# A change to a kernel

A Trainium2 kernel in raw Bass. Each change is traced through the code before it is run; then its result is given, and at the end why.

## The inputs

From the reference program:

~~~python
D_MODEL = 1024
BATCH = 1
SEQ = 512
DEPTH = 2
A_HEADS = 4
A_NOPE = 64
A_ROPE = 32
A_V = 64
Q_LORA = 192
KV_LORA = 128
ROPE_THETA = 10000.0
B_HEADS = 4
B_DIM = 64
DILATED_PATTERNS = ((128, 1), (512, 4), (2048, 16))
DIL_BLOCK = 128
C_HEADS = 4
C_DIM = 64
IDX_HEADS = 8
IDX_DIM = 32
IDX_TOPK_MAX = 256
D_HEADS = 4
D_QK = 32
D_V = 64
BRANCH_WIDTH = 256
MIX_WIDTH = 4 * BRANCH_WIDTH
NUM_BUCKETS = 32
MAX_DISTANCE = 2048
BIAS_HEADS = B_HEADS + C_HEADS + D_HEADS
Q_BLOCK = 128
NEG_INF = -1e30
EPS = 1e-6
SPLIT_SIZES = (
    Q_LORA, KV_LORA, A_ROPE, BRANCH_WIDTH,
    BRANCH_WIDTH, BRANCH_WIDTH, BRANCH_WIDTH, BRANCH_WIDTH,
    BRANCH_WIDTH, BRANCH_WIDTH, BRANCH_WIDTH, IDX_HEADS * IDX_DIM, IDX_DIM, IDX_HEADS, BRANCH_WIDTH,
    2 * D_HEADS * D_QK, 2 * D_HEADS * D_QK, D_HEADS * D_V, BRANCH_WIDTH,
)
IN_COLS = sum(SPLIT_SIZES)
kernel_name = "hybrid_mla_dilated_dsa_diff_parallel_heads"
_drawn_inputs = setup_inputs
def setup_inputs(seed: int = 0) -> dict:
    key = jax.random.key(seed)
    ks = jax.random.split(key, 12)
    nrm = jax.random.normal
    return {
        "x": nrm(ks[0], (BATCH, SEQ, D_MODEL), jnp.float32),
        "w_in": nrm(ks[1], (DEPTH, D_MODEL, IN_COLS), jnp.float32) * D_MODEL ** -0.5,
        "w_out": nrm(ks[2], (DEPTH, MIX_WIDTH, D_MODEL), jnp.float32) * MIX_WIDTH ** -0.5,
        "norm_pre": 1.0 + 0.05 * nrm(ks[3], (DEPTH, D_MODEL), jnp.float32),
        "norm_post": 1.0 + 0.05 * nrm(ks[4], (DEPTH, D_MODEL), jnp.float32),
        "mla_q_norm": 1.0 + 0.05 * nrm(ks[5], (DEPTH, Q_LORA), jnp.float32),
        "mla_kv_norm": 1.0 + 0.05 * nrm(ks[6], (DEPTH, KV_LORA), jnp.float32),
        "mla_w_uq": nrm(ks[7], (DEPTH, Q_LORA, A_HEADS * (A_NOPE + A_ROPE)), jnp.float32) * Q_LORA ** -0.5,
        "mla_w_ukv": nrm(ks[8], (DEPTH, KV_LORA, A_HEADS * (A_NOPE + A_V)), jnp.float32) * KV_LORA ** -0.5,
        "diff_lambda": 0.1 * nrm(ks[9], (DEPTH, 4, D_QK), jnp.float32),
        "diff_subln": 1.0 + 0.05 * nrm(ks[10], (DEPTH, D_V), jnp.float32),
        "rel_bias": 0.5 * nrm(ks[11], (NUM_BUCKETS, BIAS_HEADS), jnp.float32),
    }
def setup_inputs(seed=0):
    import zlib
    import numpy as np
    out = dict(_drawn_inputs(seed))
    spreads = {}
    factors = {'mla_q_norm': 3.823}
    for name, (base, spread) in spreads.items():
        noise = np.random.default_rng([zlib.crc32(name.encode()), seed]).standard_normal(out[name].shape)
        drawn = base * np.exp(spread * noise) if base else spread * noise
        out[name] = jnp.asarray(drawn.astype(out[name].dtype))
    for name, factor in factors.items():
        out[name] = (out[name] * factor).astype(out[name].dtype)
    return out
~~~

## The kernel

This version passes the check below. Parts that the changes do not touch are left out, as marked.

~~~python
from contextlib import ExitStack
import numpy as np
import concourse.bass as bass
from concourse import mybir
F32 = mybir.dt.float32
F32R = mybir.dt.float32r
ALU = mybir.AluOpType
ACT = mybir.ActivationFunctionType
AX_X = mybir.AxisListType.X
P = 128
DEPTH, SEQ, DM = 2, 512, 1024
NB = SEQ // P
KC = DM // P
HD = 64
HEADS = 4
A_QK, A_ROPE, QL, KVL = 96, 32, 192, 128
IDXH, DQK = 8, 32
TOPK = 128
NEG = -1e30
MARK = -3.0e38
EPS = 1e-6
BUCKETS = 32
TABLE_W = SEQ + P
OFF = {}
_at = 0
for _n, _w in (("cq", 192), ("ckv", 128), ("kr", 32), ("ga", 256), ("bq", 256), ("bk", 256), ("bv", 256),
               ("gb", 256), ("cqq", 256), ("ck", 256), ("cv", 256), ("qi", 256), ("ki", 32), ("wi", 8),
               ("gc", 256), ("dq", 256), ("dk", 256), ("dv", 256), ("gd", 256)):
    OFF[_n] = _at
    _at += _w
IN_COLS = _at
GROUPS = [
    ("cv", [(OFF["cv"], 256), (OFF["wi"], 8)], True),
    ("cq", [(OFF["cq"], 192), (OFF["kr"], 32), (OFF["ki"], 32)], False),
    ("qi", [(OFF["qi"], 256)], False),
    ("dq", [(OFF["dq"], 256)], False),
    ("dk", [(OFF["dk"], 256)], False),
    ("dv", [(OFF["dv"], 256)], True),
    ("gd", [(OFF["gd"], 256)], False),
    ("gb", [(OFF["gb"], 256)], False),
    ("ckv", [(OFF["ckv"], 128)], False),
    ("bq", [(OFF["bq"], 256)], False),
    ("bk", [(OFF["bk"], 256)], False),
    ("cqq", [(OFF["cqq"], 256)], False),
    ("ck", [(OFF["ck"], 256)], False),
    ("bv", [(OFF["bv"], 256)], True),
    ("gc", [(OFF["gc"], 256)], False),
    ("ga", [(OFF["ga"], 256)], False),
]
NGI = len(GROUPS)
NGO = 4
NG = NGI + NGO
GO_W = DM // NGO
GW = 264
GI = {g[0]: i for i, g in enumerate(GROUPS)}
WIDTH = [sum(w for _, w in g[1]) for g in GROUPS] + [GO_W] * NGO
SLOTS = 3
SEL_BLOCKS = (3, 2, 1)
N_CONSTS = 12
TOPK_ROUNDS = 3 * TOPK // 8
BRANCHES = "DBCA"
JOBS = [(b, h) for b in BRANCHES for h in range(HEADS)]
NJ = len(JOBS)
MAPS = [2 if b == "D" else 1 for b, _ in JOBS]
WID = [P * (q + 1) for q in range(NB)]
POFF = [P * q * (q + 1) // 2 for q in range(NB)]
PACK = POFF[-1] + WID[-1]
TOFF = [sum(P * (NB - k) for k in range(kb)) for kb in range(NB)]
HEAD_UNITS = [("u", 0), ("u", 1), ("unit", "cv", 0), ("u", 2), ("unit", "cv", 1), ("unit", "cv", 2), ("u", 3),
              ("unit", "cv", 3)]
FIRST_START = [("hmean", 0), ("hmean", 1), ("hnorm", 0), ("hmean", 2), ("hnorm", 1), HEAD_UNITS[0], ("hnorm", 2),
               ("hmean", 3), HEAD_UNITS[1], ("hnorm", 3)] + HEAD_UNITS[2:]
NEXT_START = [("hnorm", 0), ("hmean", 1)], [("hnorm", 1), ("hmean", 2), HEAD_UNITS[0]], \
    [("hmean", 3), HEAD_UNITS[1], ("hnorm", 2), HEAD_UNITS[2], ("hnorm", 3)] + HEAD_UNITS[3:]
def layer_steps():
    feat = lambda g: [("unit", g, 0), ("unit", g, 1)]
    tok = lambda g: [("unit", g, tb) for tb in range(NB)]
    rounds = [0]
    def topk(n):
        a = rounds[0]
        rounds[0] = min(a + n, TOPK_ROUNDS)
        return [("topk", a, rounds[0])] if rounds[0] > a else []
    st = HEAD_UNITS + feat("cq") + feat("qi")
    for i, unit in enumerate((("dq", 0), ("dq", 1), ("dk", 0), ("dk", 1))):
        st += [("unit", *unit), ("idx", 2 * i), ("idx", 2 * i + 1)]
    for unit in tok("dv"):
        st += [unit] + topk(2)
    for unit in feat("gd"):
        st += [unit] + topk(4)
    extra = {0: feat("gb"), 1: [("unit", "ckv", 0)], 2: feat("bq"), 3: feat("bk"), 4: feat("cqq"), 5: feat("ck"),
             6: tok("bv"), 7: feat("gc"), 8: [("unit", "ga", 0)], 9: [("unit", "ga", 1)],
             10: [("aup", 0), ("aup", 1)], 11: [("aup", 2), ("aup", 3)]}
    for j in range(NJ + 2):
        n = MAPS[j] * NB if j < NJ else 0
        ex = extra.get(j, [])
        half = (len(ex) + 1) // 2
        if n:
            st += [("scores", j, 0, 3)]
        if 0 < j <= NJ:
            st += [("norm", j - 1)]
        st += topk(1)
        st += ex[:half]
        if 0 < j <= NJ:
            st += [("turn", j - 1, 0), ("turn", j - 1, 1)]
        if n:
            st += [("scores", j, 3, min(6, n))]
        if j - 3 in (1, 3):
            st += [("dnorm", (j - 3) // 2)]
        st += topk(2) + ex[half:] + topk(2)
        if j >= 2:
            st += [("pv", j - 2)]
            if j - 2 in (1, 3):
                st += [("dsquares", (j - 2) // 2)]
        if 0 < j <= NJ:
            st += [("turn", j - 1, 2), ("turn", j - 1, 3)]
        if n > 6:
            st += [("scores", j, 6, n)]
        if j == 0:
            st += topk(1)
        st += {5: [("fill", 8)], 6: [("fill", 9)], 7: [("fill", 10)], 8: [("squares_a",), ("fill", 11)],
               9: [("aup_head",)]}.get(j, [])
        st += [("mix", k) for k in {11: (6, 7), 12: (2, 3), 13: (4,), 14: (5,), 16: (0,)}.get(j, ())]
    st += [("mix", 1)]
    assert rounds[0] == TOPK_ROUNDS
    return st
STEPS = layer_steps()
def sequence():
    seq = [(0, s) for s in FIRST_START]
    for l in range(DEPTH):
        seq += [(l, s) for s in STEPS[len(HEAD_UNITS):]] + [(l, ("y01",))]
        more = ([("hmean", 0)], *NEXT_START) if l + 1 < DEPTH else [()] * NB
        for tb in range(NB):
            seq += [(l, ("y", tb)), (l, ("hupdate", tb))] + [(l + 1, s) for s in more[tb]]
    return seq
SEQUENCE = sequence()
def units_of(step):
    k = step[0]
    if k == "u":
        return ["dve", "dve"]
    if k == "unit":
        if step[1] in ("cv", "dv", "bv", "ckv"):
            return ["act"]
        return ["act"] if step[1:] == ("cq", 0) else ["dve"]
    if k == "dnorm":
        return ["dve"]
    if k == "aup_head":
        return ["dve", "dve"]
    if k == "aup":
        return ["dve", "act", "act", "act"]
    return []
def highs_of(step):
    if step[0] == "u":
        return [True, True]
    if step[0] == "unit":
        return [units_of(step) == ["dve"]]
    return [False] * len(units_of(step))
UNIT_AT, UNIT_READER, UNIT_HIGH = {}, [], []
for _s in STEPS:
# ... lines 159 to 161 left out
NU = len(UNIT_READER)
def emptied(n, who):
    full, rest = divmod(n + 1, NU)
    return full * UNIT_READER.count(who) + UNIT_READER[:rest].count(who)
def highs(n):
    full, rest = divmod(n + 1, NU)
    return full * UNIT_HIGH.count(True) + UNIT_HIGH[:rest].count(True)
ROOTS = [(l, s) for l, s in SEQUENCE if s[0] in ("hmean", "dsquares", "aup_head", "y")]
ROOT_AT = {r: i for i, r in enumerate(ROOTS)}
def y_count(l, c, tb):
    return l * NGO * NB + (c * NB + tb + 1 if c < 2 else 2 * NB + 2 * tb + c - 1)
NS_IDX = IDXH * (NB - 1)
NSJ = NB * sum(MAPS)
S_AT = [NB * sum(MAPS[:j]) for j in range(NJ + 1)]
NS = NS_IDX + NSJ
STACKED = [("qi", 0), ("qi", 1), ("dq", 0), ("dq", 1), ("dk", 0), ("dk", 1)]
STACK_DMAS = 12
MIX_ORDER = [6, 7, 2, 3, 4, 5, 0, 1]
def probs_buffers(j):
    return [2 * (j % 2), 2 * (j % 2) + 1] if JOBS[j][0] == "D" else [j % 4]
def last_user(j):
    mine = set(probs_buffers(j))
    for i in range(j - 1, -1, -1):
        if mine & set(probs_buffers(i)):
            return i
    return None
def group_ended_by(step):
    if step[0] != "unit":
        return None
    _, cols, token = GROUPS[GI[step[1]]]
    last = NB - 1 if token else (sum(w for _, w in cols) + P - 1) // P - 1
    return GI[step[1]] if step[2] == last else None
LAST_UNIT = [UNIT_AT[s] for g in range(NGI) for s in STEPS if group_ended_by(s) == g]
def trunk(nc, x, w_in, w_out, norm_pre, norm_post, mla_q_norm, mla_kv_norm, mla_w_uq, mla_w_ukv,
          diff_lambda, diff_subln, rel_bias, onehot, headrows, rope_cc, rope_ss, ident_in, out):
    lam_init = [0.8 - 0.6 * float(np.exp(-0.3 * l)) for l in range(DEPTH)]
    h_dram = nc.dram_tensor("h_dram", [SEQ, DM], F32, kind="Internal").ap()
    strips_dram = nc.dram_tensor("strips_dram", [13, P, SEQ], F32, kind="Internal").ap()
    table_dram = nc.dram_tensor("table_dram", [13, TABLE_W], F32, kind="Internal").ap()
    with ExitStack() as ctx:
# ... lines 202 to 204 left out
        def room(name, nbytes):
            arena[name] = top[0]
            top[0] += (nbytes + 31) // 32 * 32
            assert top[0] <= nc.sbuf_usable_end, (name, top[0] - nc.sbuf_usable_end)
        def at(name, room_name, shape, dt, skip=0):
            return nc.alloc_sbuf_tensor_at(name, shape, dt, offset=arena[room_name] + skip)
        KB = 1024
        room("raw", SLOTS * KC * GW * 4)
        room("high", SLOTS * KC * GW * 4)
        room("uT", 32 * KB)
        room("gate", 16 * KB)
        for i in range(4):
            room(f"probs{i}", PACK * 4)
# ... lines 218 to 224 left out
        room("select", (PACK - P) * 4)
        room("kidx", 2 * KB)
        room("strips", 8 * KB)
        room("mask", 2 * KB)
# ... lines 229 to 231 left out
        room("small", 4 * KB)
        w_raw = at("w_raw", "raw", [P, SLOTS, KC, GW], F32)
        w_low = at("w_low", "raw", [P, SLOTS, KC, GW], F32R)
        w_high = at("w_high", "high", [P, SLOTS, KC, GW], F32R)
        uT = at("uT", "uT", [P, 2, KC, SEQ], F32R)
        mix = at("mix", "uT", [P, 2, KC, SEQ], F32R)
        gate = at("gate", "gate", [P, KC, SEQ], F32)
        probs = [at(f"probs{i}", f"probs{i}", [P, PACK], F32) for i in range(4)]
        turned = [at(f"turned{i}", f"turned{i}", [P, PACK], F32) for i in range(2)]
        values = [at(f"values{i}", f"values{i}", [P, NB, HEADS * HD], F32) for i in range(2)]
        hX = at("hX", "X", [P, NB, DM], F32)
        qidx = at("qidx", "X", [P, IDXH, SEQ], F32R)
        dqk = [at(f"dqk{c}", "YX"[c], [P, 2, 4, SEQ], F32R) for c in range(2)]
        cqk = at("cqk", "X", [P, 2, 2, 2, SEQ], F32R)
        bqk = at("bqk", "Y", [P, 2, 2, 2, SEQ], F32R)
        aqk = at("aqk", "Y", [P, 2, HEADS, SEQ], F32)
        yg = at("yg", "Y", [P, NB, DM], F32)
        staging = at("staging", "staging", [P, 2, 2, SEQ], F32R)
        tokq = [at(f"tokq{i}", "staging", [P, HEADS, A_QK], F32, skip=1536 * i) for i in range(2)]
        tokk = [at(f"tokk{i}", "staging", [P, HEADS, A_QK], F32, skip=3072 + 1536 * i) for i in range(2)]
        ropet = at("ropet", "staging", [P, HEADS, A_ROPE], F32, skip=6144)
        kr = at("kr", "staging", [P, NB, A_ROPE], F32, skip=6656)
        kr2 = at("kr2", "staging", [P, NB, A_ROPE], F32, skip=7168)
        krx = at("krx", "staging", [P, NB, A_ROPE], F32, skip=7680)
        odsq = at("odsq", "staging", [P, NB, 2, HD], F32)
        sq = at("sq", "staging", [P, 3, SEQ], F32)
        od = at("od", "staging", [P, NB, 2, HD], F32, skip=2 * KB)
        tanh = at("tanh", "kidx", [P, SEQ], F32)
        select = at("select", "select", [P, PACK - P], F32)
        kidx = at("kidx", "kidx", [P, SEQ], F32R)
        strips = at("strips", "strips", [P, HEADS, SEQ], F32)
        mask = at("mask", "mask", [P, SEQ], F32)
        latq = at("latq", "latent", [P, 2, SEQ], F32)
        wuq = at("wuq", "wuq", [P, 2, HEADS * A_QK], F32)
        wukv = at("wukv", "wukv", [P, HEADS * P], F32)
        latkv = at("latkv", "latent", [P, SEQ], F32, skip=4 * KB)
        u = [at(f"u{i}", f"probs{i}", [P, DM], F32) for i in range(2)]
        waste = at("waste", "probs2", [P, DM], F32)
        gpre = at("gpre", "turned0", [P, DM], F32)
        gpost = at("gpost", "turned1", [P, DM], F32)
        u_in = [hX[:, t, :] for t in range(NB)]
        hot = at("hot", "Y", [34, TABLE_W], F32)
        heads13 = at("heads13", "Y", [34, 13], F32, skip=3 * KB)
        table = at("table", "Y", [13, TABLE_W], F32, skip=4 * KB)
        lamin = at("lamin", "Y", [P, DEPTH, 4, DQK], F32, skip=8 * KB)
        lampr = at("lampr", "Y", [P, DEPTH, 2, DQK], F32, skip=10 * KB)
        tiny_at = [arena["small"]]
        def tiny(name, shape):
            n = (4 * int(np.prod(shape[1:])) + 31) // 32 * 32
            t = nc.alloc_sbuf_tensor_at(name, shape, F32, offset=tiny_at[0])
            tiny_at[0] += n
            assert tiny_at[0] <= top[0]
            return t
        ident = tiny("ident", [P, P])
        cc = tiny("cc", [P, NB, A_ROPE])
# ... lines 287 to 305 left out
        bank = ctx.enter_context(nc.psum_tensor("bank", [P, 8, 512], F32))
        WORK, SCORE, TURN, PV = 0, 2, 5, 7
        def sem(name):
            return ctx.enter_context(nc.semaphore(name))
# ... lines 310 to 321 left out
        u_ready = sem("u_ready")
        unit_ready, high_written = sem("unit_ready"), sem("high_written")
        emptied_by = {"act": sem("emptied_by_act"), "dve": sem("emptied_by_dve")}
        stack_loaded = [sem(f"stack_loaded{i}") for i in range(len(STACKED))]
        scores_ready, relu_done, index_added = sem("scores_ready"), sem("relu_done"), sem("index_added")
# ... lines 327 to 336 left out
        def wait_unit_emptied(eng, n):
            who = UNIT_READER[n % NU]
            eng.wait_ge(emptied_by[who], emptied(n, who))
        def wait_w_loaded(eng, g):
            eng.wait_ge(w_loaded[g % SLOTS], 16 * sum(len(GROUPS[i % NG][1]) if i % NG < NGI else 1
                                                      for i in range(g % SLOTS, g + 1, SLOTS)))
        def wait_w_used(eng, g):
            l, i = divmod(g, NG)
            if i < NGI:
                eng.wait_ge(unit_ready, l * NU + LAST_UNIT[i] + 1)
            else:
                eng.wait_ge(y_ready, y_count(l, i - NGI, NB - 1))
        def jobs_scored(l, j):
            return l * NSJ + S_AT[j + 1]
        def wait_gated(eng, l, k):
            if k >= 6:
                eng.wait_ge(emptied_by["dve"], emptied(l * NU + UNIT_AT[("dnorm", k - 6)], "dve"))
            else:
                j = {2: 5, 3: 7, 4: 9, 5: 11, 0: 13, 1: 15}[k]
                eng.wait_ge(pv_emptied, l * NJ + j + 1)
# ... lines 357 to 359 left out
        def _(sp):
# ... lines 361 to 378 left out
            def spread(row, n):
                return bass.AP(tensor=row.tensor, offset=row.offset, ap=[[0, P], [1, n]])
# ... lines 381 to 403 left out
            STRIP_ROW = {"B": 0, "C": 4, "D": 8}
            for l, step in SEQUENCE:
# ... lines 406 to 413 left out
                    def load_strip(dst, row):
                        return sp.dma_start(dst, strips_dram[row])
                    load_strip(mask[:], 12).then_inc(mask_loaded, 16)
                if step[0] == "unit" and step[1:] in STACKED:
# ... lines 418 to 423 left out
                    if c == 1 and name != "qi":
                        sp.wait_ge(scores_ready, l * NS + NS_IDX // (2 if name == "dq" else 1))
                    parts = (0, 1, 0) if name == "dk" else (0, 0, 1)
                    for r in range(3):
# ... lines 428 to 481 left out
            def low(g):
                if g >= DEPTH * NG:
                    return
                pool.wait_ge(w_high_done, g + 1)
                w = WIDTH[g % NG]
                s = g % SLOTS
                nc.gpsimd.tensor_tensor(w_low[:, s, :, 0:w], w_raw[:, s, :, 0:w], w_high[:, s, :, 0:w].bitcast(F32),
                                        ALU.subtract).then_inc(w_low_done, 1)
            def root(r):
                pool.wait_ge(means_ready, r + 1)
                nc.gpsimd.tensor_tensor(roots[:, r, :], means[:, r % 2, :], minus_half[:], ALU.pow
                                        ).then_inc(roots_ready, 1)
# ... lines 494 to 521 left out
        def _(act):
            steps = [0]
            def after(ins):
                steps[0] += 1
                ins.then_inc(scalar_step, 1)
                act.wait_ge(scalar_step, steps[0])
            relus = [0]
            def high(g):
                if g >= DEPTH * NG:
                    return
                wait_w_loaded(act, g)
                w = WIDTH[g % NG]
                nc.scalar.activation(w_high[:, g % SLOTS, :, 0:w], w_raw[:, g % SLOTS, :, 0:w], ACT.Copy
                                     ).then_inc(w_high_done, 1)
            squared = {squares_summed: 0, y_squared: 0}
            def waste_free(done):
                for what, n in squared.items():
                    if n:
                        act.wait_ge(what, n)
                squared[done] += 1
            def square_h(l, tb):
                waste_free(squares_summed)
                if l == 0:
                    act.wait_ge(h_loaded[tb], 16)
                else:
                    act.wait_ge(h_updated, (l - 1) * NB + tb + 1)
                src = u_in[tb] if l == 0 else hX[:, tb, :]
                nc.scalar.activation(waste[:], src, ACT.Square, accum_out=sumsq[:, tb:tb + 1]
                                     ).then_inc(squares_summed, 1)
            def square_y(l, tb, half):
                waste_free(y_squared)
                act.wait_ge(y_ready, y_count(l, 2 * half + 1, tb))
                nc.scalar.activation(waste[:, 0:512], bank[:, 2 * tb + half, :], ACT.Square,
                                     accum_out=ysq[:, tb, half:half + 1]).then_inc(y_squared, 1)
            def high_u(l, tb):
                for half in range(2):
                    n = l * NU + UNIT_AT[("u", tb)] + half
                    act.wait_ge(unit_ready, n + 1)
                    nc.scalar.activation(uT[:, 0, 4 * half:4 * half + 4, tb * P:(tb + 1) * P],
                                         bank[:, WORK + n % 2, :].rearrange("p (k t) -> p k t", k=4),
                                         ACT.Copy).then_inc(high_written, 1)
            for l, step in SEQUENCE:
                kind = step[0]
                if kind == "hmean":
                    square_h(l, step[1])
                if (l, step) == (0, ("hmean", 2)):
                    high(0)
                if step == ("hmean", 3):
                    high(l * NG + 1)
                if kind == "u":
                    high_u(l, step[1])
                if (l, step) == (0, ("unit", "qi", 0)):
                    act.wait_ge(lam_dots, 1)
                    nc.scalar.activation(lamdot[:].rearrange("p l e -> p (l e)"),
                                         lamdot[:].rearrange("p l e -> p (l e)"), ACT.Exp).then_inc(lam_exp, 1)
                if kind == "unit":
                    name, c = step[1:]
                    n = l * NU + UNIT_AT[step]
                    b = bank[:, WORK + n % 2, :]
                    scale = {"qi": 1 / 16, "dq": DQK ** -0.5, "cqq": HD ** -0.5, "bq": HD ** -0.5}.get(name, 1.0)
                    if step[1:] in STACKED:
                        s = STACKED.index(step[1:])
                        if s >= 2:
                            act.wait_ge(stack_loaded[s - 2], 16 * STACK_DMAS * (l + 1))
                    if name in ("bv",):
                        act.wait_ge(pv_ready, l * NJ + 4)
                    if name in ("bq", "bk"):
                        act.wait_ge(scores_ready, l * NS + NS_IDX + S_AT[2])
                    if name in ("cqq", "ck"):
                        act.wait_ge(scores_ready, l * NS + NS_IDX + S_AT[4])
                    if name[0] == "g" and n > 0:
                        act.wait_ge(emptied_by["dve"], emptied(n - 1, "dve"))
                    act.wait_ge(unit_ready, n + 1)
                    if name in ("cv", "dv", "bv"):
                        v = values[1] if name == "cv" else values[0]
                        if name == "cv":
                            nc.scalar.activation(wi[:, c, :], b[:, 256:264], ACT.Copy)
                        nc.scalar.activation(v[:, c, :], b[:, 0:256], ACT.Copy).then_inc(emptied_by["act"], 1)
                    elif step[1:] == ("cq", 0):
                        nc.scalar.activation(latq[:, 0, :], b, ACT.Copy).then_inc(emptied_by["act"], 1)
                    elif step[1:] == ("cq", 1):
                        nc.scalar.activation(latq[0:96, 1, :], b[0:96, :], ACT.Copy)
                        nc.scalar.activation(kidx[64:96, :], b[96:128, :], ACT.Copy)
                        nc.scalar.activation(kidx[0:32, :], b[96:128, :], ACT.Copy).then_inc(high_written, 1)
                    elif name == "ckv":
                        nc.scalar.activation(latkv[:], b, ACT.Copy).then_inc(emptied_by["act"], 1)
                    elif name[0] == "g":
                        nc.scalar.activation(tanh[:], b, ACT.Tanh, scale=0.5).then_inc(high_written, 1)
                    else:
                        if step[1:] in STACKED:
                            dst = staging[:, STACKED.index(step[1:]) % 2, 0, :]
                        else:
                            qk = cqk if name[0] == "c" else bqk
                            dst = qk[:, int(name[1] == "k"), 0, c, :]
                        nc.scalar.activation(dst, b, ACT.Copy, scale=scale).then_inc(high_written, 1)
                g = group_ended_by(step)
                if g is not None:
                    high(l * NG + g + 2)
                if kind == "idx":
                    for q in SEL_BLOCKS:
                        n = l * NS + step[1] * 3 + SEL_BLOCKS.index(q)
                        act.wait_ge(scores_ready, n + 1)
                        if relus[0] >= 4:
                            act.wait_ge(index_added, relus[0] - 3)
                        nc.scalar.activation(probs[relus[0] % 4][:, 0:WID[q]],
                                             bank[:, SCORE + n % 3, 0:WID[q]], ACT.Relu).then_inc(relu_done, 1)
                        relus[0] += 1
                if kind == "scores":
                    j = step[1]
                    for i in range(step[2], step[3]):
                        m, q = divmod(i, NB)
                        act.wait_ge(shifted, l * NSJ + S_AT[j] + i + 1)
                        pr = probs[probs_buffers(j)[m]][:, POFF[q]:POFF[q] + WID[q]]
                        nc.scalar.activation(pr, pr, ACT.Exp, bias=negmax[:, j % 4, m, q:q + 1], scale=-1.0,
                                             accum_out=sums[:, j % 4, m, q:q + 1]).then_inc(exp_done, 1)
                if kind == "turn":
                    j, kb = step[1:]
                    jj = l * NJ + j
                    if kb == 0 and jj >= 2:
                        act.wait_ge(pv_ready, jj - 1)
                    if kb == 0 and j == 0 and l > 0:
                        act.wait_ge(u_ready, (l + 1) * NB)
                    t = jj * NB + kb
                    w = P * (NB - kb)
                    act.wait_ge(turn_ready, t + 1)
                    nc.scalar.activation(turned[j % 2][:, TOFF[kb]:TOFF[kb] + w], bank[:, TURN + t % 2, 0:w],
                                         ACT.Copy).then_inc(turn_emptied, 1)
                if kind == "squares_a":
                    act.wait_ge(emptied_by["dve"], emptied(l * NU + UNIT_AT[("dnorm", 1)], "dve"))
                    wait_unit_emptied(act, l * NU + UNIT_AT[("unit", "ckv", 0)])
                    nc.scalar.activation(sq[:, 0, :], latq[:, 0, :], ACT.Square)
                    nc.scalar.activation(sq[0:64, 1, :], latq[0:64, 1, :], ACT.Square)
                    nc.scalar.activation(sq[:, 2, :], latkv[:], ACT.Square).then_inc(lat_squared, 1)
                if kind == "aup":
                    tb = step[1]
                    n = l * NU + UNIT_AT[step]
                    r = ROOT_AT[l, ("aup_head",)]
                    if tb == 0:
                        act.wait_ge(roots_ready, r + 1)
# ... lines 661 to 666 left out
                    nc.scalar.activation(tokk[tb % 2][:, :, 0:HD], kv[:, :, 0, :], ACT.Copy,
                                         scale=roots[:, r, 4 + tb:5 + tb])
                    nc.scalar.activation(tokk[tb % 2][:, :, HD:A_QK],
                                         kr[:, tb, :].unsqueeze(1).to_broadcast([P, HEADS, A_ROPE]), ACT.Copy)
                    nc.scalar.activation(values[0][:, tb, :].rearrange("p (h d) -> p h d", h=HEADS),
                                         kv[:, :, 1, :], ACT.Copy,
                                         scale=roots[:, r, 4 + tb:5 + tb]).then_inc(emptied_by["act"], 1)
                    for i in range(2):
                        act.wait_ge(unit_ready, n + 3 + i)
                        nc.scalar.activation(aqk[0:A_QK, i, :, tb * P:(tb + 1) * P],
                                             bank[0:A_QK, WORK + (n + 2 + i) % 2, :].rearrange(
                                                 "p (h t) -> p h t", h=HEADS),
                                             ACT.Copy).then_inc(emptied_by["act"], 1)
                if kind == "mix":
                    k = step[1]
                    wait_gated(act, l, k)
                    nc.scalar.activation(mix[:, 0, k, :], gate[:, k, :], ACT.Copy).then_inc(mix_high, 1)
                if kind == "y01":
                    high(l * NG + NGI + 2)
# ... lines 686 to 692 left out
        def _(dve):
            steps = [0]
            def after(ins):
                steps[0] += 1
                ins.then_inc(vector_step, 1)
                dve.wait_ge(vector_step, steps[0])
            relus = [0]
            def mean_h(l, tb):
                r = ROOT_AT[l, ("hmean", tb)]
                dve.wait_ge(squares_summed, l * NB + tb + 1)
                if r >= 2:
                    dve.wait_ge(roots_ready, r - 1)
                nc.vector.tensor_scalar(means[:, r % 2, 0:1], sumsq[:, tb:tb + 1], 1.0 / DM, EPS, ALU.mult, ALU.add
                                        ).then_inc(means_ready, 1)
            def norm_h(l, tb):
                r = ROOT_AT[l, ("hmean", tb)]
                n = l * NU + UNIT_AT[("u", tb)]
                dve.wait_ge(roots_ready, r + 1)
                if tb == 0:
                    dve.wait_ge(gpre_loaded, 16 * (l + 1))
                if tb >= 2:
                    dve.wait_ge(unit_ready, l * NU + UNIT_AT[("u", tb - 2)] + 2)
                src = u_in[tb] if l == 0 else hX[:, tb, :]
                nc.vector.scalar_tensor_tensor(u[tb % 2][:], src, roots[:, r, 0:1], gpre[:], ALU.mult, ALU.mult
                                               ).then_inc(u_ready, 1)
            def low_u(l, tb):
                for half in range(2):
                    n = l * NU + UNIT_AT[("u", tb)] + half
                    dve.wait_ge(high_written, highs(n))
                    ks, ts = slice(4 * half, 4 * half + 4), slice(tb * P, (tb + 1) * P)
                    nc.vector.tensor_tensor(uT[:, 1, ks, ts], bank[:, WORK + n % 2, :].rearrange("p (k t) -> p k t", k=4),
                                            uT[:, 0, ks, ts].bitcast(F32), ALU.subtract).then_inc(emptied_by["dve"], 1)
            after(nc.vector.memset(means[:], 1.0))
            def lambda_dots():
                pair = lamin[:].rearrange("p l (e t) d -> p l e t d", t=2)
                after(nc.vector.tensor_tensor(lampr[:], pair[:, :, :, 0, :], pair[:, :, :, 1, :], ALU.mult))
                nc.vector.tensor_reduce(lamdot[:], lampr[:], AX_X, ALU.add).then_inc(lam_dots, 1)
            def lambdas():
                dve.wait_ge(lam_exp, 1)
                after(nc.vector.tensor_tensor(neglam[:], lamdot[:, :, 1], lamdot[:, :, 0], ALU.subtract))
                for l in range(DEPTH):
                    after(nc.vector.tensor_scalar(neglam[:, l:l + 1], neglam[:, l:l + 1], -lam_init[l], None, ALU.add))
                    after(nc.vector.tensor_scalar(subln[:, l:l + 1], subln[:, l:l + 1], 0.5 * (1.0 - lam_init[l]), None,
                                                  ALU.mult))
            def select_round(r):
                q = SEL_BLOCKS[r // 16]
                row = select[:, POFF[q] - P:POFF[q] - P + WID[q]]
                after(nc.vector.max(best[:], row))
                after(nc.vector.match_replace(row, best[:], row, MARK))
            def normalise(l, j):
# ... lines 743 to 745 left out
                if MAPS[j] == 2:
# ... lines 747 to 749 left out
                    for q in range(NB):
                        sl = slice(POFF[q], POFF[q] + WID[q])
                        ins = nc.vector.scalar_tensor_tensor(probs[bufs[0]][:, sl], probs[bufs[1]][:, sl],
                                                             coef[:, i, q:q + 1], probs[bufs[0]][:, sl],
                                                             ALU.mult, ALU.add)
                else:
                    after(nc.vector.reciprocal(inv[:, i, 0], sums[:, i, 0]))
# ... lines 757 to 761 left out
            for l, step in SEQUENCE:
                kind = step[0]
                if kind == "hmean":
                    mean_h(l, step[1])
                if kind == "hnorm":
                    norm_h(l, step[1])
                if kind == "u":
                    low_u(l, step[1])
                if (l, step) == (0, ("unit", "cq", 1)):
                    dve.wait_ge(table_ready, 1)
                    nc.vector.tensor_copy(table[:, 0:512], bank[0:13, SCORE, :])
                    nc.vector.tensor_copy(table[:, 512:TABLE_W], bank[0:13, SCORE + 1, 0:TABLE_W - 512]
                                          ).then_inc(table_copied, 1)
                    dve.wait_ge(consts_loaded, 16 * N_CONSTS)
                    lambda_dots()
                if (l, step) == (0, ("unit", "qi", 1)):
                    lambdas()
                if kind == "unit" and UNIT_READER[UNIT_AT[step]] == "dve":
                    name, c = step[1:]
                    n = l * NU + UNIT_AT[step]
                    b = bank[:, WORK + n % 2, :]
                    scale = {"qi": 1 / 16, "dq": DQK ** -0.5, "cqq": HD ** -0.5, "bq": HD ** -0.5}.get(name, 1.0)
                    dve.wait_ge(high_written, highs(n))
                    if name == "cq":
                        ins = nc.vector.tensor_tensor(kidx[32:64, :], b[96:128, :], kidx[0:32, :].bitcast(F32),
                                                      ALU.subtract)
                    elif name[0] == "g":
                        k = 2 * "abcd".index(name[1]) + c
                        ins = nc.vector.scalar_tensor_tensor(gate[:, k, :], tanh[:], 1.0, b, ALU.add, ALU.mult)
                    else:
                        if step[1:] in STACKED:
                            s = STACKED.index(step[1:])
                            hi, lo = staging[:, s % 2, 0, :], staging[:, s % 2, 1, :]
                        else:
                            qk = cqk if name[0] == "c" else bqk
                            hi, lo = (qk[:, int(name[1] == "k"), part, c, :] for part in range(2))
                        ins = nc.vector.scalar_tensor_tensor(lo, b, scale, hi.bitcast(F32), ALU.mult, ALU.subtract)
                    ins.then_inc(emptied_by["dve"], 1)
                if kind == "idx":
                    h = step[1]
                    for q in SEL_BLOCKS:
                        row = select[:, POFF[q] - P:POFF[q] - P + WID[q]]
                        if h == 0:
                            dve.wait_ge(mask_loaded, 16)
                            wait_unit_emptied(dve, l * NU + UNIT_AT[("unit", "cv", NB - 1)])
                        before = mask[:, SEQ - WID[q]:SEQ] if h == 0 else row
                        dve.wait_ge(relu_done, relus[0] + 1)
                        if h > 0:
                            dve.wait_ge(index_added, relus[0] - 2)
                        nc.vector.scalar_tensor_tensor(row, probs[relus[0] % 4][:, 0:WID[q]], wi[:, q, h:h + 1],
                                                       before, ALU.mult, ALU.add).then_inc(index_added, 1)
                        relus[0] += 1
                if kind == "topk":
                    if step[1] == 0:
                        dve.wait_ge(index_added, relus[0])
                    for r in range(step[1], step[2]):
                        select_round(r)
                if kind == "topk" and step[2] == TOPK_ROUNDS:
                    nc.vector.tensor_scalar(select[:], select[:], 0.5 * MARK, NEG, ALU.is_gt, ALU.mult
                                            ).then_inc(select_done, 1)
                if kind == "scores":
                    j = step[1]
                    br, h = JOBS[j]
                    if br != "A":
                        dve.wait_ge(strips_loaded[h], 16 * (3 * l + BRANCHES.index(br) + 1))
                    if br == "C":
                        dve.wait_ge(bias_ready, l * HEADS + h + 1)
                    elif last_user(j) is not None:
                        dve.wait_ge(turn_ready, NB * (l * NJ + last_user(j) + 1))
                    for i in range(step[2], step[3]):
# ... lines 832 to 834 left out
                        sl = probs[probs_buffers(j)[m]][:, POFF[q]:POFF[q] + WID[q]]
                        bias = mask[:, SEQ - WID[q]:SEQ] if br == "A" else \
                            sl if br == "C" and q > 0 else strips[:, h, SEQ - WID[q]:SEQ]
                        nc.vector.tensor_tensor_reduce(sl, bank[:, SCORE + n % 3, 0:WID[q]], bias, -1.0, 3.0e38,
                                                       ALU.add, ALU.min, negmax[:, j % 4, m, q:q + 1]
                                                       ).then_inc(shifted, 1)
                if kind == "norm":
                    normalise(l, step[1])
                if kind == "pv":
# ... lines 844 to 846 left out
                    if br == "D":
                        if h % 2 == 0 and (h > 0 or l > 0):
                            dve.wait_ge(unit_ready, (l if h else l - 1) * NU + UNIT_AT[("dnorm", 0 if h else 1)] + 1)
                        nc.vector.tensor_tensor(od[:, :, h % 2, :],
# ... lines 851 to 853 left out
                    else:
                        k, half = 2 * "ABC".index(br) + h // 2, h % 2
                        g = gate[HD * half:HD * (half + 1), k, :]
                        nc.vector.scalar_tensor_tensor(g, bank[0:HD, PV, :], 0.5, g, ALU.mult, ALU.mult
                                                       ).then_inc(pv_emptied, 1)
                if kind == "dsquares":
                    r = ROOT_AT[l, step]
                    dve.wait_ge(pv_emptied, l * NJ + 2 * step[1] + 2)
                    after(nc.vector.tensor_tensor(odsq[:], od[:], od[:], ALU.mult))
                    after(nc.vector.tensor_reduce(dsum[:].rearrange("p (t h) -> p t h", h=2), odsq[:], AX_X, ALU.add))
                    nc.vector.tensor_scalar(means[:, r % 2, :], dsum[:], 1.0 / HD, EPS, ALU.mult, ALU.add
                                            ).then_inc(means_ready, 1)
# ... lines 866 to 869 left out
                if kind == "dnorm":
# ... lines 871 to 873 left out
                    nc.vector.scalar_tensor_tensor(gate[:, k, :], bank[:, WORK + n % 2, :], subln[:, l:l + 1],
                                                   gate[:, k, :], ALU.mult, ALU.mult).then_inc(emptied_by["dve"], 1)
                if kind == "aup_head":
                    n = l * NU + UNIT_AT[step]
# ... lines 878 to 886 left out
                    nc.vector.tensor_scalar(means[:, r % 2, 4:8], s8[:, 4:8], 1.0 / KVL, EPS, ALU.mult, ALU.add
                                            ).then_inc(means_ready, 1)
                    nc.vector.tensor_copy(coef[:, 0, 0:1], s8[:, 0:1]).then_inc(emptied_by["dve"], 1)
                    dve.wait_ge(unit_ready, n + 2)
                    after(nc.vector.tensor_copy(krx[:], bank[:, WORK + (n + 1) % 2, 0:NB * A_ROPE].rearrange(
# ... lines 892 to 895 left out
                    after(nc.vector.tensor_tensor(kr[:], krx[:], cc[:], ALU.mult))
                    nc.vector.tensor_tensor(kr[:], kr[:], kr2[:], ALU.add).then_inc(kr_ready, 1)
                    nc.vector.tensor_copy(coef[:, 0, 0:1], krx[:, 0, 0:1]).then_inc(emptied_by["dve"], 1)
                if kind == "aup":
                    tb = step[1]
# ... lines 901 to 907 left out
                    nc.vector.tensor_scalar(t[:].rearrange("p h d -> p (h d)"), bank[:, WORK + n % 2, 0:HEADS * A_QK],
                                            roots[:, r, tb:tb + 1], None, ALU.mult).then_inc(emptied_by["dve"], 1)
                    wait_unit_emptied(dve, n)
                    rot = t[:, :, HD:A_QK]
# ... lines 912 to 915 left out
                    after(nc.vector.tensor_tensor(rot, rot, each(cc, 0, A_ROPE), ALU.mult))
                    nc.vector.tensor_tensor(rot, rot, ropet[:], ALU.add).then_inc(tokq_ready, 1)
                if kind == "mix":
                    k = step[1]
                    dve.wait_ge(mix_high, l * KC + MIX_ORDER.index(k) + 1)
                    nc.vector.tensor_tensor(mix[:, 1, k, :], gate[:, k, :], mix[:, 0, k, :].bitcast(F32),
                                            ALU.subtract).then_inc(mix_low, 1)
                if kind == "y":
# ... lines 924 to 930 left out
                    nc.vector.tensor_scalar(means[:, r % 2, 0:1], dsum[:, 0:1], 1.0 / DM, EPS,
                                            ALU.mult, ALU.add).then_inc(means_ready, 1)
                    nc.vector.tensor_tensor(yg[:, tb, :], bank[:, 2 * tb:2 * tb + 2, :].rearrange("p b c -> p (b c)"),
                                            gpost[:], ALU.mult).then_inc(y_emptied, 1)
                if kind == "hupdate":
# ... lines 936 to 940 left out
                    nc.vector.scalar_tensor_tensor(hX[:, tb, :], yg[:, tb, :], roots[:, r, 0:1], hX[:, tb, :],
                                                   ALU.mult, ALU.add).then_inc(h_updated, 1)
        @block.tensor
        def _(pe):
            def work_bank(n):
                if n >= 2:
                    wait_unit_emptied(pe, n - 2)
                return bank[:, WORK + n % 2, :]
            def score_bank(l, i):
                n = l * NS + i
                if n >= 3:
                    ll, ii = divmod(n - 3, NS)
                    if ii < NS_IDX:
                        pe.wait_ge(relu_done, ll * NS_IDX + ii + 1)
                    else:
                        pe.wait_ge(shifted, ll * NSJ + ii - NS_IDX + 1)
                return bank[:, SCORE + n % 3, :]
            def turn_in(l, tb):
                n = l * NU + UNIT_AT[("u", tb)]
                pe.wait_ge(u_ready, l * NB + tb + 1)
                if l > 0 and tb == 0:
                    pe.wait_ge(y_emptied, (l - 1) * NB + 1)
                for half in range(2):
                    b = work_bank(n + half)
                    for k in range(4):
                        c = (4 * half + k) * P
                        ins = nc.tensor.transpose(b[:, k * P:(k + 1) * P], u[tb % 2][:, c:c + P], ident[:])
                    ins.then_inc(unit_ready, 1)
            def three(out_ap, lh, ll, rh, rl, start, stop):
                nc.tensor.matmul(out_ap, lh, rh, start=start, stop=False)
                nc.tensor.matmul(out_ap, lh, rl, start=False, stop=False)
                return nc.tensor.matmul(out_ap, ll, rh, start=False, stop=stop)
            def output(l, c, tb):
                g = l * NG + NGI + c
                s = g % SLOTS
                pe.wait_ge(w_low_done, g + 1)
                ts = slice(tb * P, (tb + 1) * P)
                b = bank[:, 2 * tb + c // 2, (c % 2) * GO_W:(c % 2 + 1) * GO_W]
                for i, k in enumerate(MIX_ORDER):
                    if c == 0 and tb == 0:
                        pe.wait_ge(mix_low, l * KC + i + 1)
                    ins = three(b, mix[:, 0, k, ts], mix[:, 1, k, ts], w_high[:, s, k, 0:GO_W],
                                w_low[:, s, k, 0:GO_W], i == 0, i == KC - 1)
                ins.then_inc(y_ready, 1)
            pe.wait_ge(ident_loaded, 16)
            for l, step in SEQUENCE:
# ... lines 987 to 1015 left out
                if kind == "idx":
                    h = step[1]
                    if h == 0:
                        wait_unit_emptied(pe, l * NU + UNIT_AT[("unit", "cq", 1)])
                        if l == 0:
                            pe.wait_ge(table_copied, 1)
# ... lines 1022 to 1025 left out
                    for i, q in enumerate(SEL_BLOCKS):
                        b = score_bank(l, h * 3 + i)
                        nc.tensor.matmul(b[:, 0:WID[q]], qidx[0:96, h, q * P:(q + 1) * P], kidx[0:96, 0:WID[q]],
                                         start=True, stop=True).then_inc(scores_ready, 1)
                if kind == "scores":
                    j = step[1]
# ... lines 1032 to 1035 left out
                    if br in "CB" and h == 0:
                        wait_unit_emptied(pe, l * NU + UNIT_AT[("unit", "ck" if br == "C" else "bk", 1)])
                    if br == "A" and h == 0:
                        wait_unit_emptied(pe, l * NU + UNIT_AT[("aup", NB - 1)] + 3)
# ... lines 1040 to 1122 left out
                if kind == "aup":
# ... lines 1124 to 1131 left out
                    b = work_bank(n + 1)
                    nc.tensor.matmul(b, latkv[:, ts], wukv[:], start=True, stop=True).then_inc(unit_ready, 1)
                    for i, tok in enumerate((tokq, tokk)):
                        if i == 0:
# ... lines 1136 to 1153 left out
_INS = ["x", "w_in", "w_out", "norm_pre", "norm_post", "mla_q_norm", "mla_kv_norm", "mla_w_uq", "mla_w_ukv",
        "diff_lambda", "diff_subln", "rel_bias"]
def bucket_of(n):
    exact = BUCKETS // 2
    nf = np.maximum(n, exact).astype(np.float32)
    large = exact + (np.log(nf / np.float32(exact)) / np.float32(np.log(2048 / exact))
                     * np.float32(BUCKETS - exact)).astype(np.int32)
    return np.where(n < exact, n, np.minimum(large, BUCKETS - 1))
# ... lines 1162 to 1181 left out
def kernel(**inputs):
# ... lines 1183 to 1186 left out
    for name, a in [(n, inputs[n]) for n in _INS] + list(constants().items()):
        a = np.ascontiguousarray(a)
        arrays[f"in_{name}"] = a
        args.append(nc.dram_tensor(f"in_{name}", a.shape, mybir.dt.from_np(a.dtype), kind="ExternalInput").ap())
    args.append(nc.dram_tensor("out_h", (1, SEQ, DM), F32, kind="ExternalOutput").ap())
# ... lines 1192 to 1195 left out
~~~

## The check

Each version is built for the chip and then run in the instruction-level simulator with its race detector on. The run must end, and the outputs must be finite and agree with the reference within bounds. A version can fail by a data race, a semaphore race, a deadlock, NaN or inf, wrong values, a read of memory that it has not written, or a refusal by the build. The simulator fills memory that was never written with NaN and refuses most reads of bytes that still belong to an earlier tile.

## Change 1, to the kernel above

~~~diff
--- before.py
+++ after.py
@@ -33,10 +33,10 @@
     ("cv", [(OFF["cv"], 256), (OFF["wi"], 8)], True),
     ("cq", [(OFF["cq"], 192), (OFF["kr"], 32), (OFF["ki"], 32)], False),
     ("qi", [(OFF["qi"], 256)], False),
+    ("dv", [(OFF["dv"], 256)], True),
     ("dq", [(OFF["dq"], 256)], False),
+    ("gd", [(OFF["gd"], 256)], False),
     ("dk", [(OFF["dk"], 256)], False),
-    ("dv", [(OFF["dv"], 256)], True),
-    ("gd", [(OFF["gd"], 256)], False),
     ("gb", [(OFF["gb"], 256)], False),
     ("ckv", [(OFF["ckv"], 128)], False),
     ("bq", [(OFF["bq"], 256)], False),
@@ -75,19 +75,16 @@
 def layer_steps():
     feat = lambda g: [("unit", g, 0), ("unit", g, 1)]
     tok = lambda g: [("unit", g, tb) for tb in range(NB)]
+    idx = lambda a, b: [("idx", h) for h in range(a, b)]
+    dv, dq, dk, gd, gb = tok("dv"), feat("dq"), feat("dk"), feat("gd"), feat("gb")
     rounds = [0]
-    def topk(n):
+    def topk(n=1):
         a = rounds[0]
         rounds[0] = min(a + n, TOPK_ROUNDS)
         return [("topk", a, rounds[0])] if rounds[0] > a else []
-    st = HEAD_UNITS + feat("cq") + feat("qi")
-    for i, unit in enumerate((("dq", 0), ("dq", 1), ("dk", 0), ("dk", 1))):
-        st += [("unit", *unit), ("idx", 2 * i), ("idx", 2 * i + 1)]
-    for unit in tok("dv"):
-        st += [unit] + topk(2)
-    for unit in feat("gd"):
-        st += [unit] + topk(4)
-    extra = {0: feat("gb"), 1: [("unit", "ckv", 0)], 2: feat("bq"), 3: feat("bk"), 4: feat("cqq"), 5: feat("ck"),
+    st = HEAD_UNITS + feat("cq") + [("unit", "qi", 0)] + dv[:2] + [("unit", "qi", 1), dq[0]] + dv[2:]
+    st += idx(0, 2) + [gd[0]] + idx(2, 4) + [dq[1]] + [dk[0]] + idx(4, 6) + [gd[1]] + idx(6, 8) + [gb[0]] + topk(2)
+    extra = {0: [dk[1], gb[1]], 1: [("unit", "ckv", 0)], 2: feat("bq"), 3: feat("bk"), 4: feat("cqq"), 5: feat("ck"),
              6: tok("bv"), 7: feat("gc"), 8: [("unit", "ga", 0)], 9: [("unit", "ga", 1)],
              10: [("aup", 0), ("aup", 1)], 11: [("aup", 2), ("aup", 3)]}
     for j in range(NJ + 2):
@@ -98,29 +95,33 @@
             st += [("scores", j, 0, 3)]
         if 0 < j <= NJ:
             st += [("norm", j - 1)]
-        st += topk(1)
-        st += ex[:half]
+        st += topk()
+        for e in ex[:half]:
+            st += [e] + topk()
         if 0 < j <= NJ:
             st += [("turn", j - 1, 0), ("turn", j - 1, 1)]
         if n:
             st += [("scores", j, 3, min(6, n))]
         if j - 3 in (1, 3):
             st += [("dnorm", (j - 3) // 2)]
-        st += topk(2) + ex[half:] + topk(2)
+        st += topk()
+        for e in ex[half:]:
+            st += [e] + topk()
         if j >= 2:
             st += [("pv", j - 2)]
             if j - 2 in (1, 3):
                 st += [("dsquares", (j - 2) // 2)]
+        st += topk()
         if 0 < j <= NJ:
             st += [("turn", j - 1, 2), ("turn", j - 1, 3)]
         if n > 6:
             st += [("scores", j, 6, n)]
-        if j == 0:
-            st += topk(1)
-        st += {5: [("fill", 8)], 6: [("fill", 9)], 7: [("fill", 10)], 8: [("squares_a",), ("fill", 11)],
-               9: [("aup_head",)]}.get(j, [])
+        st += topk() if j < 7 else topk(TOPK_ROUNDS)
+        st += {7: [("fill", 8)], 8: [("squares_a",), ("fill", 9)], 9: [("aup_head",), ("fill", 10)], 10: [("fill", 11)],
+               }.get(j, [])
         st += [("mix", k) for k in {11: (6, 7), 12: (2, 3), 13: (4,), 14: (5,), 16: (0,)}.get(j, ())]
     st += [("mix", 1)]
+    print([x for x in st if x[0]=="topk"][-3:])
     assert rounds[0] == TOPK_ROUNDS
     return st
 STEPS = layer_steps()
~~~

### Trace

**Step 1. The diff, hunk by hunk.**
- `GROUPS`: the order becomes cv 0, cq 1, qi 2, dv 3, dq 4, gd 5, dk 6, gb 7, then ckv 8 as before. This touches weight slots `g % SLOTS`, `GI`, `LAST_UNIT`.
- `layer_steps` head: dv moves between qi and dq. gd[0], dq[1], dk[0], gd[1] go among the idx steps. gb[0] and two topk rounds follow. dk[1] and gb[1] go into `extra[0]`. Touched: work banks 0 and 1, score banks 2 to 4, `kidx`/`tanh`, `staging`, `qidx`/`dqk`, `unit_ready`, `high_written`, `emptied_by`.
- Job loop: topk rounds are spread singly; at j = 7 everything left is run.
- Fills: 8 at j = 7, 9 at j = 8, 10 at j = 9, 11 at j = 10.
- A `print` at build time.

**Step 2. Weight slots.** Are groups finished in index order, and is each high part issued before use? The new step list is qi0, dv0, dv1, qi1, dq0, dv2, dv3, idx0, idx1, gd0, idx2, idx3, dq1, dk0, idx4, idx5, gd1, idx6, idx7, gb0, then in j = 0 dk1 and gb1. Ending order is qi 2, dv 3, dq 4, gd 5, dk 6, gb 7: ascending.

ACT issues `high(l * NG + g + 2)` at a group's end:
- dv(3) at cq1, before dv0.
- dq(4) at qi1, before dq0.
- gd(5) at dv3, before gd0.
- dk(6) at dq1, before dk0.
- gb(7) at gd1, before gb0.

For slots, gd uses slot 2 after qi ended, dk slot 0 after dv3, and gb slot 1 after dq1. `LAST_UNIT` is looked up per group, so `wait_w_used` follows the new places. `load_group` is left out, so its queue position is not judged.

**Step 3. Staging and stacking.** `STACKED.index` order is still the step order qi0, qi1, dq0, dq1, dk0, dk1, and halves alternate by `s % 2`. ACT waits `stack_loaded[s - 2]` before rewriting. The copies into room X for dq1 wait `scores_ready` at `l * NS + 12`. That is four heads times three blocks, so heads 0 to 3 of `qidx` (8 KiB, exactly the query half of `dqk[1]`) have been read. dq1 stands after idx3. dk1 waits for 24 and stands after idx7. No cycle appears: the twelfth score needs only relus and index additions already ahead of dq1.

**Step 4. dk1 after `("scores", 0, 0, 3)`.** Does job 0 need it? D heads 0 and 1 use `dqk[0]`, which is chunk 0 (dq0, dk0). dk1 feeds heads 2 and 3, jobs 2 and 3. The PE waits for D jobs are left out; by the printed layout nothing is missing.

**Step 5. Room `kidx`.** The aliases are
`tanh = at("tanh", "kidx", [P, SEQ], F32)` and
`kidx = at("kidx", "kidx", [P, SEQ], F32R)`.
Both occupy the same 2 KiB per partition. Every g unit writes `tanh[:]` on all 128 partitions. Every idx step reads `kidx[0:96, 0:WID[q]]`.

Before the change, gd0 followed idx7, so its `unit_ready` came after all idx matmuls in PE's program order. The Trainium skill's TensorE page says matmuls start and complete in program order, so the old order protected `kidx`. Now gd0 stands after idx1, while idx2 to idx7 still have to read `kidx`. Does some wait keep the tanh away, or restore the keys?

**Step 6. The waits, for layer 0.** Unit numbers: 8 u units and 4 cv units interleave, with u counting two each, so u and cv take 0 to 11. cq0 12, cq1 13, qi0 14, dv0 15, dv1 16, qi1 17, dq0 18, dv2 19, dv3 20, gd0 21.

ACT at gd0:
- `act.wait_ge(emptied_by["dve"], emptied(n - 1, "dve"))` covers readers through unit 20, of which the latest on DVE is dq0.
- `act.wait_ge(unit_ready, n + 1)` is met by 22, the end of gd0's own matmuls.
- Then `nc.scalar.activation(tanh[:], b, ACT.Tanh, scale=0.5)` writes.

No wait names the scores of idx2 onward. None could, because PE issues them after gd0.

PE at idx2: `score_bank(0, 6)` has n = 6, so n - 3 = 3 and it waits `relu_done` for 4. The next two wait for 5 and 6. ACT issued six relus for idx0 and idx1 before the gd0 tanh, so these waits can be satisfied before the tanh has started. The three matmuls therefore read `kidx` while ACT may be writing `tanh`. Lines 1022 to 1025 of PE's idx branch are left out; the printed waits on `kidx` stand under `h == 0` only.

For the middle trip, idx3's first matmul has n = 9 and waits `relu_done` for 7. The seventh relu stands behind the tanh on ACT's queue, so this read comes after the tanh and takes tanh values as keys. The last trip, idx7, reads the tanh of gd1, which stands between idx5 and idx6.

**Step 7. Is the clash closed elsewhere?** `kidx` is filled only in the cq1 unit: ACT writes 64:96 and 0:32, DVE writes 32:64. No step after gd0 refills it within the layer. The suspicion stands on two counts: an unordered read/write pair (idx2 against the tanh), and destroyed keys for idx3 to idx7. The index scores choose which 128 keys survive per row, so the C branch would be wrong even on a lucky schedule. The values stay finite, since tanh lies in [-1, 1].

DVE's read of `tanh` for gd0 waits `high_written`, and the next tanh writer waits for that reader, so tanh itself is not harmed.

**Step 8. Remaining places.** `values[0]` gets dv earlier, and its previous reader (the A branch of the former layer) is ahead in PE's order before `unit_ready`. gb0's tanh follows idx7 on PE, which is safe. dv0 and dv1 need banks through `wait_unit_emptied(pe, n - 2)`, counted from `UNIT_READER`, which is built from the new `STEPS`.

Topk: the C jobs are 8 to 11, and `topk(TOPK_ROUNDS)` at j = 7 completes the 48 rounds, before `("fill", 8)`. The first topk follows idx7 and waits `index_added`. The assertion holds and `print` receives a plain list. Each of fills 9 to 11 is issued one job step before the scores that need it, after earlier users of its buffer. No deadlock shows.

**Step 9. Weighing.** The kernel should build and get as far as idx2 of layer 0. There the ACT tanh of gd0 and the PE reads of the same room are ordered by nothing printed. A race detector should report it before any output is compared. The destroyed keys for idx3 to idx7 come second, and would be met only if the race went unreported. The forecast is a data race on the `kidx` room.

Verdict before the run: it fails with a data race (chance of passing: 3 in 100).

### Result

The version failed with a data race.

~~~text
RaceCondition: Single-core race (core 0)
WRITE(tanh_83) without proper synchronization with prior op READ(kidx_85) which is PE instruction #377, but this WRITE is only synchronized with PE instructions through #376.
Prior Instruction I-4116 :  PE Matmult wait:S[relu_done]>=4 out=[dt.float32@bank_set+1024:[[4096, 128], [1, 512]]] in=[dt.float32r@kidx_85_set:[[512, 96], [1, 512]], dt.float32r@qidx_64_set+1408:[[4096, 96], [1, 128]]] start_tensor_calc=True stop_tensor_calc=True tile_size=(128, 128) tile_position=(0, 0)  update:S[scores_ready]++1
Current Instruction I-747 : ACT Activation wait:S[unit_ready]>=22 out=[dt.float32@tanh_83_set:[[512, 128], [1, 512]]] in=[dt.float32@bank_set+512:[[4096, 128], [1, 512]], 0, 0.5, 0] func=ActivationFunctionType.Tanh  update:S[high_written]++1
~~~

## Trying a fix

Steps 5 and 6 found this: `tanh_83` is gd0's tanh, waiting `unit_ready` 22; `kidx_85` is read by PE #377, an idx2 matmul waiting `relu_done` 4. gd's tanh needs other bytes; `latkv`'s lie unused until ckv. gd1's identical clash is mended too.

~~~diff
--- before.py
+++ after.py
@@ -259,4 +259,5 @@
         od = at("od", "staging", [P, NB, 2, HD], F32, skip=2 * KB)
         tanh = at("tanh", "kidx", [P, SEQ], F32)
+        tanh_d = at("tanh_d", "latent", [P, SEQ], F32, skip=4 * KB)
         select = at("select", "select", [P, PACK - P], F32)
         kidx = at("kidx", "kidx", [P, SEQ], F32R)
@@ -608,5 +609,6 @@
                         nc.scalar.activation(latkv[:], b, ACT.Copy).then_inc(emptied_by["act"], 1)
                     elif name[0] == "g":
-                        nc.scalar.activation(tanh[:], b, ACT.Tanh, scale=0.5).then_inc(high_written, 1)
+                        th = tanh_d if name == "gd" else tanh
+                        nc.scalar.activation(th[:], b, ACT.Tanh, scale=0.5).then_inc(high_written, 1)
                     else:
                         if step[1:] in STACKED:
@@ -789,5 +791,6 @@
                     elif name[0] == "g":
                         k = 2 * "abcd".index(name[1]) + c
-                        ins = nc.vector.scalar_tensor_tensor(gate[:, k, :], tanh[:], 1.0, b, ALU.add, ALU.mult)
+                        th = tanh_d if name == "gd" else tanh
+                        ins = nc.vector.scalar_tensor_tensor(gate[:, k, :], th[:], 1.0, b, ALU.add, ALU.mult)
                     else:
                         if step[1:] in STACKED:
~~~

Both gd tanh values leave `kidx` intact through idx7; gb0 follows idx7 on PE. ACT's gb0 wait covers DVE's read of gd1 before ckv rewrites `latkv`, and the next layer's `unit_ready` follows the old PE reads. No space or semaphore count is added. The remaining risk is a second fault in the reordered steps, likely at left-out PE, SP or Pool waits. Chance of passing: 80 in 100.

The patched version passed the check.

The pass confirms that both gd tanh values can lie in `latkv`'s bytes with change 1's step order kept; the patched version was not run on a chip. That `latkv`'s bytes in the `latent` room have no other user while gd needs them rests partly on left-out lines, among them those that lay out the room. The patch cures the fault, adds no wait and gives up nothing of the change, but ties gd to a place before ckv. `gb`, `gc` and `ga` still write over `kidx`, safely, as they stand after idx7. The gd1 half was not tested alone. The forecast's "likely at left-out PE, SP or Pool waits" was a guess; no second fault showed.

## Why change 1 failed

The deciding rule comes from the message: a write must be synchronised with the prior read. The code supplies the alias, and the Trainium skill's architecture page calls unsynchronised access to the same memory a real hazard. Before the change only gd's place after idx7 protected the keys, through `unit_ready`. A chip would be harmed too: idx3's first matmul stands behind the tanh and takes its values as keys (not run).

The trace in hindsight. Steps 5 and 6 decided it.

One reason in step 6 is false: "None could, because PE issues them after gd0". A wait for `scores_ready` 9 before the tanh could be met in layer 0, because idx2's matmuls need only relus that precede the tanh. From idx3 on such a wait would block, as relu 7 lies behind the tanh. Step 8 is also wrong that `topk(TOPK_ROUNDS)` at j = 7 completes the 48 rounds: 45 are done by the end of j = 6, and the first three `topk()` calls of j = 7 add the last three, so that call adds nothing. The rounds still end before `("fill", 8)`.

The result settles the doubt whether a left-out line in PE's idx branch or elsewhere orders this pair: none does. The remarks on slots and fills rested partly on `load_group` and fill code left out; the patched version kept this step order and passed. Wrong values were not run.

To carry over. When a step that writes a scratch tensor is moved earlier, look up which other tensor shares its room and check that every remaining read of what that tensor now holds is ordered before the write, by a wait or by the position the move gave up.
